# A change to a kernel

A Trainium2 kernel in Tile. Each change is traced through the code before it is run; then its result is given, and at the end why.

## The inputs

From the reference program:

~~~python
D_MODEL = 1024
BATCH = 1
SEQ = 1024
DEPTH = 1
D_MIX = 2 * D_MODEL
ATTN_WIDTH = D_MIX // 2
V_HEAD_DIM = 128
QK_HEAD_DIM = V_HEAD_DIM // 2
ATTN_HEADS = ATTN_WIDTH // V_HEAD_DIM
Q_WIDTH = ATTN_HEADS * 2 * QK_HEAD_DIM
K_WIDTH = ATTN_HEADS * 2 * QK_HEAD_DIM
V_WIDTH = ATTN_HEADS * V_HEAD_DIM
LRU_WIDTH = D_MIX - ATTN_WIDTH
LRU_BLOCKS = 8
LRU_BLOCK = LRU_WIDTH // LRU_BLOCKS
LRU_C = 8.0
CONV_WIDTH = 4
Q_BLOCK = 128
NORM_EPS = 1e-6
IN_SPLITS = (Q_WIDTH, K_WIDTH, V_WIDTH, ATTN_WIDTH, LRU_WIDTH, LRU_WIDTH)
D_IN_PROJ = sum(IN_SPLITS)
SPLIT_POINTS = tuple(int(v) for v in np.cumsum(IN_SPLITS)[:-1])
SSD_D_INNER = 1024
SSD_HEAD_DIM = 64
SSD_HEADS = SSD_D_INNER // SSD_HEAD_DIM
SSD_GROUPS = 2
SSD_STATE = 128
SSD_CONV = 4
SSD_CHUNK = 128
SSD_CONV_DIM = SSD_D_INNER + 2 * SSD_GROUPS * SSD_STATE
ATTN_HEAD_DIM = 128
ATTN_HEADS_PER_GROUP = 4
DILATED_GROUPS = ((128, 1), (512, 4), (2048, 16))
ATTN_WIDTH_2 = ATTN_HEADS_2 * ATTN_HEAD_DIM
EPS = 1e-6
def setup_inputs(seed=0):
    out = dict(first_inputs(seed))
    for name, value in second_inputs(seed + 1).items():
        if name != "x":
            out[name + "_2"] = value
    return out
def setup_inputs(seed=0):
    import zlib
    import numpy as np
    out = dict(_drawn_inputs(seed))
    spreads = {}
    factors = {'lambda_q1': 3.446,
     'lambda_q2': 8.0,
     'b_rgate': 8.0,
     'b_igate': 8.0,
     'b_ada_2': 3.487,
     'conv_b_2': 8.0,
     'd_skip_2': 8.0,
     'ssd_norm_w_2': 5.191,
     'q_norm_w_2': 8.0,
     'k_norm_w_2': 8.0,
     'pool_scale_2': 4.861}
    for name, (base, spread) in spreads.items():
        noise = np.random.default_rng([zlib.crc32(name.encode()), seed]).standard_normal(out[name].shape)
        drawn = base * np.exp(spread * noise) if base else spread * noise
        out[name] = __import__('jax').numpy.asarray(drawn.astype(out[name].dtype))
    for name, factor in factors.items():
        out[name] = (out[name] * factor).astype(out[name].dtype)
    return out
~~~

## The kernel

This version passes the check below. Parts that the changes do not touch are left out, as marked.

~~~python
import math
from contextlib import ExitStack
import numpy as np
import concourse.bass as bass
import concourse.tile as tile
from concourse import mybir
from concourse._compat import with_exitstack
from concourse.masks import make_identity
F32 = mybir.dt.float32
F32R = mybir.dt.float32r
AF = mybir.ActivationFunctionType
ALU = mybir.AluOpType
AX = mybir.AxisListType
P = 128
S = 1024
D = 1024
NT = S // P
# ... lines 18 to 33 left out
def tile_kernel(ctx, tc, A, out):
    nc = tc.nc
    dma = nc.sync.dma_start
    pool = ctx.enter_context(tc.tile_pool(name="sb", bufs=1))
    PS = []
    def psum_pool(name):
        if PS:
            PS.pop().close()
        PS.append(ExitStack())
        return PS[-1].enter_context(tc.tile_pool(name=name, bufs=1, space=bass.MemoryType.PSUM))
    psum = psum_pool("ps")
    dram = ctx.enter_context(tc.tile_pool(name="dr", bufs=1, space=bass.MemoryType.DRAM))
    BUFS = {"H": 16, "W": 16, "ex": 4, "ga": 2}
    def g(tag, name, dt=F32, shape=(P, 1024)):
        return pool.tile(list(shape), dt, name=name, tag=tag, bufs=BUFS[tag])
    def hslot(name, shape=(P, 1024)):
        return g("H", name, F32R, shape)
    def wt(name, dt=F32, shape=(P, 512)):
        return pool.tile(list(shape), dt, name=name, tag="wt", bufs=5)
# ... lines 53 to 57 left out
    def small(name, w=8, tag="sm"):
        if w > 8:
            return pool.tile([P, w], F32, name=name, tag="smx", bufs=2)
        return pool.tile([P, w], F32, name=name, tag=tag, bufs=SB[tag])
    ps_ring = [0, ("mm",)]
    def mm_ps(name):
# ... lines 64 to 69 left out
        return psum.tile([P, 512], F32, name=name, tag="mm", bufs=2)
    def s_ps(name):
        return psum.tile([P, 1024], F32, name=name, tag="s", bufs=2)
    def t_ps(name):
        return psum.tile([P, 512], F32, name=name, tag="t", bufs=2)
    def const(name, w, dt=F32):
        return pool.tile([P, w], dt, name=name, bufs=1)
    def load_w(src, kg, n, name="w"):
        wr = pool.tile([P, kg, n], F32, name=name + "r", tag="wr", bufs=2)
        dma(wr, src)
        wh = pool.tile([P, kg, n], F32R, name=name + "h", tag="wh", bufs=3)
        wl = pool.tile([P, kg, n], F32R, name=name + "l", tag="wl", bufs=3)
        split(wh, wl, wr)
        return wh, wl
    def split(hi, lo, src):
        nc.scalar.activation(hi, src, AF.Copy)
        nc.vector.tensor_tensor(lo, src, hi.bitcast(F32), op=ALU.subtract)
# ... lines 87 to 101 left out
    def stream(items, xh, xl, at=3):
        step, late = 0, []
        for load, hf, post in items:
            wh, wl = load()
# ... lines 106 to 119 left out
        for _, x in late:
# ... lines 121 to 128 left out
    def adv(gen, n):
        for _ in range(n):
            next(gen, None)
    def mm3(pp, sh, sl, mh, ml, first, last):
        nc.tensor.matmul(pp, sh, mh, start=first, stop=False)
        nc.tensor.matmul(pp, sh, ml, start=False, stop=False)
        nc.tensor.matmul(pp, sl, mh, start=False, stop=last)
# ... lines 136 to 140 left out
    ident = const("ident", P)
# ... lines 142 to 149 left out
    for hf in range(2):
        xn = []
        for tt in range(4):
            t = hf * 4 + tt
            xt = g("W", "xt")
# ... lines 155 to 169 left out
    def softplus(dst, z, T):
        e, r, r2, acc = T
# ... lines 172 to 181 left out
        nc.vector.tensor_tensor(acc, acc, r, op=ALU.mult)
        nc.vector.scalar_tensor_tensor(dst, z, 0.0, acc, op0=ALU.max, op1=ALU.add)
# ... lines 184 to 203 left out
    def load_split_H(src, kg, n, tag="H", name="wo"):
        wr = pool.tile([P, kg, n], F32, name=name + "r", tag="wr", bufs=2)
        dma(wr, src)
        wh, wl = g(tag, name + "h", F32R, (P, kg, n)), g(tag, name + "l", F32R, (P, kg, n))
        split(wh, wl, wr)
        return wh, wl
# ... lines 210 to 214 left out
    def ada(j, ta="W", tr="ga"):
        acc = g(ta, "ada")
        for k in range(8):
            wr = g(tr, "adar")
# ... lines 219 to 282 left out
    ps_ring[1] = ("mm", "s")
    for n in range(8):
        if n == 7:
            hd_f, hd_t = diff_heads(0)
            adv(hd_f, 64)
        wh, wl = load_w(A["w1t"][32 + n], 8, P, "wx")
        xl_ = g("ex", "xlru", F32, (P, 1028))
        nc.vector.memset(xl_[:, 0:3], 0.0)
        for hf in range(2):
            pp = proj_T(wh, wl, hh, hl, hf, "plx")
            nc.scalar.activation(xl_[:, 3 + hf * 512:3 + hf * 512 + 512], pp, AF.Copy)
        xc = g("W", "xc")
# ... lines 295 to 302 left out
        for hf in range(2):
# ... lines 304 to 312 left out
        rg, gi = g("W", "rg"), g("W", "gi")
        for q, dst, bias in ((0, rg, "b_r"), (1, gi, "b_i")):
            for hf in range(2):
                c = slice(hf * 512, hf * 512 + 512)
                ws = slice(q * P, q * P + P)
# ... lines 318 to 323 left out
        nc.scalar.activation(th, rg, AF.Tanh, scale=sp8[:, n:n + 1])
        nc.scalar.activation(rg, rg, AF.Exp, scale=nsp8[:, n:n + 1])
# ... lines 326 to 330 left out
        nc.vector.tensor_tensor(gi, gi, xc, op=ALU.mult)
        nc.vector.tensor_tensor(gi, gi, m2, op=ALU.mult)
        hs = g("W", "hs")
        nc.vector.tensor_tensor_scan(hs, rg, gi, 0.0, op0=ALU.mult, op1=ALU.add)
# ... lines 335 to 345 left out
    ps_ring[1] = ("mm",)
# ... lines 347 to 349 left out
    def front(T, i):
# ... lines 351 to 355 left out
        for e in range(2):
# ... lines 357 to 367 left out
            ex = g("ex", "exp")
# ... lines 369 to 378 left out
    def back(T, F, osb, oss, r0):
# ... lines 380 to 392 left out
        def prod(lo, n_, wth, wtl):
            for b in range(0, n_, P):
                vb = vt[lo // 512][:, b // P]
                nc.tensor.matmul(po[:, 0:256], wth[:, b:b + P], vb, start=lo + b == 0, stop=False)
                nc.tensor.matmul(po[:, 0:P], wtl[:, b:b + P], vb[:, 0:P], start=False, stop=lo + b + P == ext)
# ... lines 398 to 407 left out
        t3 = w1("t3")[:, 0:P]
        nc.scalar.activation(t3, oc, AF.Square, scale=r[:, 0:1], accum_out=oss[:, ii:ii + 1])
# ... lines 410 to 417 left out
        pt = t_ps("oT")
# ... lines 419 to 425 left out
    def w_out_lru():
        W, Y = [[], []], {}
        def unit(t, hf):
            c = slice(hf * 512, hf * 512 + 512)
            yh, yl = Y[t]
            pp = mm_ps("pwo")
            for k in range(8):
                wh, wl = W[hf][k // 2]
# ... lines 434 to 441 left out
        for hf in range(2):
            for kp in range(4):
                wr = pool.tile([P, 2, 512], F32, name="wor", tag="wr", bufs=2)
                dma(wr, A["w_out"][8 + 2 * kp:10 + 2 * kp, :, 0, hf * 512:hf * 512 + 512].rearrange("k p f -> p k f"))
                wh, wl = (hslot("woh", (P, 2, 512)) for _ in range(2))
                split(wh, wl, wr)
                W[hf].append((wh, wl))
# ... lines 449 to 451 left out
        for hf in range(2):
            for t in range(3):
                yield from unit(t, hf)
        for t in range(3, NT):
            load_y(t)
            for hf in range(2):
                yield from unit(t, hf)
    NONE = iter(())
    bk, fin = NONE, NONE
    for h in range(8):
        T = hd_t
        if h < 7:
            hd_f, hd_t = diff_heads(h + 1)
        else:
            hd_f = w_out_lru()
        ga = g("ga", "gat")
        dma(ga, ga_dr[h])
        for i in range(8):
            if i % 4 == 0:
                osb = wt("osb")
                acc = (osb, small("oss", 4, "sl"), small("r0", 4, "sl"))
            adv(bk, 1)
            F = front(T, i)
            adv(hd_f, 4)
            adv(bk, 1)
            adv(hd_f, 4)
            adv(bk, 1)
            if i % 4 == 1:
                adv(fin, 2)
            if i % 4 == 0 and h + i:
                fin = finish(*pend)
                adv(fin, 1)
            bk = back(T, F, *acc)
            if i % 4 == 3:
                pend = (h, ga, i // 4, *acc)
    adv(hd_f, 4)
    adv(bk, 1)
    adv(hd_f, 2)
    adv(bk, 1)
    adv(hd_f, 2)
    adv(bk, 1)
    adv(hd_f, 4)
    fin = finish(*pend)
    adv(fin, 1)
    adv(hd_f, 8)
    adv(fin, 1)
    ps_ring[1] = ("mm", "s")
    adv(hd_f, 200)
    def to_hT(xns, t0, dh, dl, s_, b_):
        for kp in range(4):
            pt = t_ps("hT")
            for q in range(2):
                for i in range(2):
                    nc.tensor.transpose(pt[:, q * 256 + i * P:q * 256 + i * P + P],
                                        xns[i][:, (kp * 2 + q) * P:(kp * 2 + q) * P + P], ident)
            for q in range(2):
# ... lines 508 to 510 left out
                nc.scalar.activation(dh[k][:, c], pq, AF.Identity, scale=s_[:, k:k + 1], bias=b_[:, k:k + 1])
# ... lines 512 to 514 left out
    W = [load_split_H(A["w_out"][k], 1, 1024, "W") for k in range(8)]
    pg = g("ga", "pg")
# ... lines 517 to 520 left out
    for t in range(NT):
        yh, yl = load_w(yA_dr[t // 4][:, :, (t % 4) * P:(t % 4) * P + P], 8, P, "y")
        pps = [mm_ps("pwo") for _ in range(2)]
        out_rows(pps, yh, yl, W, 8)
# ... lines 525 to 527 left out
        yp = g("ex", "yp")
        dma(yp, yp_dr[t])
        xt = g("ga", "xt")
        dma(xt, A["x"][t * P:(t + 1) * P, :])
        for hf in range(2):
            c = slice(hf * 512, hf * 512 + 512)
            nc.vector.tensor_tensor(yp[:, c], yp[:, c], pps[hf], op=ALU.add)
        xn = g("ex", "xn")
        ss = small("ss", 1)
        nc.scalar.activation(xn, yp, AF.Square, accum_out=ss)
        rs = rstd_of(ss, D, 1, "n1")
        nc.vector.scalar_tensor_tensor(yp, yp, rs, pg, op0=ALU.mult, op1=ALU.mult)
        nc.vector.tensor_tensor(yp, yp, xt, op=ALU.add)
        dma(x1_dr[t], yp)
        ss2 = small("ss", 1)
        nc.scalar.activation(xn, yp, AF.Square, accum_out=ss2)
        rs2 = rstd_of(ss2, D, 1, "n2")
        nc.vector.tensor_scalar(xn, yp, rs2, None, op0=ALU.mult)
        xns.append(xn)
# ... lines 547 to 549 left out
    s2, b2, g2 = const("s2", 8), const("b2", 8), const("g2", 8)
# ... lines 551 to 554 left out
    hconv = vec[:, o_:o_ + 60]
    nc.vector.tensor_scalar(hconv, hconv, 0.5, None, op0=ALU.mult)
    xs_dr = [dram.tile([P, 8, P], F32, name=f"xs{c}") for c in range(8)]
    zs_dr = [dram.tile([P, 4, 256], F32, name=f"zs{c}") for c in range(8)]
    ys_dr = dram.tile([P, 8, S], F32, name="ys")
    th_dr = [dram.tile([P, S], F32, name=f"th{m}") for m in range(24)]
    g1_dr = dram.tile([P, D], F32, name="g1")
    BC = [g("W", "BC", F32, (P, 4, 256)) for _ in range(4)]
    ada_n = {}
    def xbc(m):
        wh, wl = load_w(A["w2x"][m], 8, P, "wx2")
        xl_ = g("ex", "xlru", F32, (P, 1028))
        nc.vector.memset(xl_[:, 0:3], 0.0)
        for hf in range(2):
            pp = proj_T(wh, wl, h2h, h2l, hf, "px2")
            nc.scalar.activation(xl_[:, 3 + hf * 512:3 + hf * 512 + 512], pp, AF.Copy)
            yield xl_
    first = [xbc(m) for m in (8, 9)]
    for x in first:
        next(x)
    to_hT(*turn)
    for m in (8, 9, 10, 11, 0, 1, 2, 3, 4, 5, 6, 7):
        if m in (8, 9):
            xl_ = next(first[m - 8])
        else:
            _, xl_ = xbc(m)
        xc = g("ga", "xc2")
        nc.vector.tensor_scalar(xc, xl_[:, 3:1027], hconv[:, 36 + m:37 + m], hconv[:, 48 + m:49 + m],
                                op0=ALU.mult, op1=ALU.add)
        for j in range(3):
            nc.vector.scalar_tensor_tensor(xc, xl_[:, j:j + 1024], hconv[:, j * 12 + m:j * 12 + m + 1], xc,
                                           op0=ALU.mult, op1=ALU.add)
        th = g("ex", "th2")
        nc.scalar.activation(th, xc, AF.Tanh)
        if m >= 8:
            for q in range(4):
                c = slice(q * 256, q * 256 + 256)
                nc.vector.scalar_tensor_tensor(BC[q][:, m - 8], th[:, c], 1.0, xc[:, c], op0=ALU.add, op1=ALU.mult)
        else:
            nc.vector.scalar_tensor_tensor(xc, th, 1.0, xc, op0=ALU.add, op1=ALU.mult)
            if m in (0, 2, 4, 6):
                j = {0: 3, 2: 4, 4: 5, 6: 2}[m]
                ada_n[j] = ada(j, "W", "W")
            if m in (2, 4, 6):
                j = {2: 3, 4: 4, 6: 5}[m]
                ada_cols(ada_n[j], j, {3: b2, 4: s2, 5: g2}[j])
            for hf in range(2):
                pt = t_ps("xsT")
                for q in range(4):
                    nc.tensor.transpose(pt[:, q * P:q * P + P], xc[:, hf * 512 + q * P:hf * 512 + q * P + P], ident)
                xo = wt("xo")
                nc.scalar.activation(xo, pt, AF.Copy)
# ... lines 607 to 610 left out
    bro = g("ga", "brow")
    dma(bro[0:1], A["b_ada_row"][2048:3072].unsqueeze(0))
    nc.vector.tensor_tensor(ag[0:1], ag[0:1], bro[0:1], op=ALU.add)
    for hf in range(2):
        c = slice(hf * 512, hf * 512 + 512)
        pp = t_ps("pg1")
        nc.tensor.matmul(pp, ones, ag[:, c], start=True, stop=True)
        go = wt("g1o")
        nc.scalar.activation(go, pp, AF.Copy, scale=0.5)
# ... lines 620 to 623 left out
    for zb in range(4):
        if zb == 0:
            wz = []
            for kk in range(4):
                wr = pool.tile([P, 2, 272], F32, name="wz0", tag="wr", bufs=2)
                dma(wr, A["w2z0"][kk])
                tg = "W"
                w0h, w0l = g(tg, "wz0h", F32R, (P, 2, 272)), g(tg, "wz0l", F32R, (P, 2, 272))
                split(w0h, w0l, wr)
                for j in range(2):
                    wz.append((w0h[:, j], w0l[:, j]))
            nn = 272
        else:
            nn = 256
            wz = []
            for kh in range(2):
                a, b = load_w(A["w2z"][zb - 1, kh], 4, 256, "wz")
                for j in range(4):
                    wz.append((a[:, j], b[:, j]))
        for t in range(NT):
            pp = mm_ps("pz")
            tc_ = slice(t * P, t * P + P)
            for k in range(8):
                mm3(pp[:, 0:nn], h2h[k][:, tc_], h2l[k][:, tc_], wz[k][0], wz[k][1], k == 0, k == 7)
            zt, zo = w1("zt"), w1("zo")
            nc.scalar.activation(zt, pp[:, 0:256], AF.Tanh, scale=0.5)
# ... lines 650 to 653 left out
    tmpx = g("ex", "dtt", F32, (P, 8, P))
    softplus(dt, dt, [tmpx[:, i] for i in range(4)])
    Aneg = small("Aneg", 16)
# ... lines 657 to 661 left out
    pa = t_ps("pac")
# ... lines 663 to 669 left out
    pr = t_ps("pacT")
    nc.tensor.transpose(pr[:, 0:P], acum, ident)
    acr = w1("acr")
    nc.vector.tensor_copy(acr[:, 0:P], pr[:, 0:P])
    ac_dr = dram.tile([8, 2, 8, P], F32, name="acT")
# ... lines 675 to 677 left out
    def gate_tile(m):
        wh, wl = load_w(A["w2g"][m], 8, P, "wgt")
        for hf in range(2):
            pp = mm_ps("pgt")
            c = slice(hf * 512, hf * 512 + 512)
            for k in range(KD):
                mm3(pp, wh[:, k], wl[:, k], h2h[k][:, c], h2l[k][:, c], k == 0, k == KD - 1)
            to = gt("gto")
            nc.scalar.activation(to, pp, AF.Tanh, scale=0.5)
            dma(th_dr[m][:, c], to)
    ps_ring[1] = ("mm",)
    st = g("W", "st")
    sth = stl = None
    def ssd_end(c, yv, rs):
# ... lines 692 to 694 left out
        yT = g("ga", "yT", F32, (P, 8, P))
        for kh in range(2):
            pt = t_ps("ysT")
            for k in range(4):
                nc.tensor.transpose(pt[:, k * P:k * P + P], yv[:, (kh * 4 + k) * P:(kh * 4 + k) * P + P], ident)
# ... lines 700 to 702 left out
    end = None
    for c in range(8):
        q, o = c // 2, (c % 2) * P
        xs = g("ex", "xs", F32, (P, 16, 64))
        dma(xs.rearrange("p h e -> p (h e)"), xs_dr[c].rearrange("p a b -> p (a b)"))
        zs = g("ga", "zs")
        dma(zs, zs_dr[c].rearrange("p a b -> p (a b)"))
        ch = slice(c * 16, c * 16 + 16)
        X = g("ex", "X", F32, (P, 16, 64))
        nc.vector.tensor_tensor(X, xs, bc_h(dt[:, ch], 64), op=ALU.mult)
        XHL = [g("W", "XHL", F32R, (P, 8, 2, 64)) for _ in range(2)]
        for gg in range(2):
            hs_ = slice(gg * 8, gg * 8 + 8)
            nc.scalar.activation(XHL[gg][:, :, 0], X[:, hs_], AF.Copy)
# ... lines 717 to 725 left out
        pt = t_ps("pcb")
# ... lines 727 to 738 left out
        for gg in range(2):
# ... lines 740 to 764 left out
            if c < 7:
# ... lines 766 to 770 left out
                else:
                    s3 = st[:, gc].rearrange("p (h e) -> p h e", h=8)
# ... lines 773 to 783 left out
        end = (c, yv, rs)
# ... lines 785 to 791 left out
    def dilated_heads(hd):
# ... lines 793 to 816 left out
        def qk_post(z):
            col = qsc if z == 0 else V("k_norm")
            raws = []
            def post(pp, hf):
# ... lines 821 to 829 left out
                def late():
# ... lines 831 to 838 left out
                    yield
# ... lines 840 to 842 left out
                    nc.vector.scalar_tensor_tensor(sq, raw, col, sq, op0=ALU.mult, op1=ALU.mult)
                    yield
                    split(perm_out(QK[z][0], hf), perm_out(QK[z][1], hf), perm_in(sq))
                return late()
            return post
        def items():
            tc.keep_in_program_order(nc.scalar.preload_act_table_set("natural_log_exp_and_others"))
            for j, post in ((12 + hd, qk_post(0)), (24 + hd, qk_post(1)), (hd, v_post)):
                yield from halves(lambda j=j: load_w(A["w2h"][j], 8, P, "wq2"), post)
        return items, VT, QK
    def merge(j, ot):
        os_ = [ot]
        for i in range(2):
            o_ = g("ex", "og", F32, (P, 8, 130))
            dma(o_, og_dr[i][j].rearrange("(b p) f -> p b f", p=P))
            os_.append(o_)
        ns = [o_[:, :, 128] for o_ in os_]
        ls = [o_[:, :, 129] for o_ in os_]
        mn, den, tm_ = small("mn"), small("den"), small("tmm")
# ... lines 862 to 864 left out
        for i in range(3):
            e_ = small("E")
            E.append(e_)
# ... lines 868 to 879 left out
        yield
        for hf in range(2):
            pt = t_ps("yaT")
            for tt in range(4):
                nc.tensor.transpose(pt[:, tt * P:tt * P + P], ot[:, hf * 4 + tt, 0:P], ident)
            yo = wt("yo")
            nc.scalar.activation(yo, pt, AF.Copy)
# ... lines 887 to 889 left out
    def all_heads():
        for hd in ORDER:
            items, VT, QK = dilated_heads(hd)
            heads[hd] = (VT, QK)
            yield from items()
        yield from u_items()
    us = []
    def u_post(pp, hf):
        if hf == 0:
            us.append(g("W", "u"))
        nc.scalar.activation(us[-1][:, hf * 512:hf * 512 + 512], pp, AF.Copy)
    def u_items():
        for i in range(8):
            yield from halves(lambda i=i: load_w(A["w2u"][i], 8, P, "wu"), u_post)
    psum = psum_pool("psc")
    hd_f = stream(all_heads(), h2h, h2l, 6)
    adv(hd_f, 48)
    def front2(hd, b, s, bias, ot):
        gi = hd // 4
        (qh, ql), (kh, kl) = heads[hd][1]
        two = (gi == 0 and b > 0) or (gi == 1 and b % 2 == 1)
        n_ = 256 if two else P
        kb0 = b - 1 if two else b
# ... lines 913 to 919 left out
        nc.vector.tensor_tensor_reduce(se, se, bias[:, 256 - n_:256], -1.0, -NEG,
                                       op0=ALU.add, op1=ALU.min, accum_out=nm)
        ex = w1("ex2")
        nc.scalar.activation(ex[:, 0:n_], se, AF.Exp, bias=nm, scale=-1.0, accum_out=ot[:, b, 129:130])
        return n_, kb0, ex
    def back2(hd, b, s, ot, F):
        n_, kb0, ex = F
        VT = heads[hd][0]
        pt, po = s[:, 256:256 + n_], s[:, 0:256]
        for kk in range(0, n_, P):
            nc.tensor.transpose(pt[:, kk:kk + P], ex[:, kk:kk + P], ident)
        wth, wtl = w1("wth2", F32R), w1("wtl2", F32R)
        split(wth[:, 0:n_], wtl[:, 0:n_], pt)
        yield
# ... lines 934 to 941 left out
        gi, j = hd // 4, hd % 4
        if gi == 1:
# ... lines 944 to 946 left out
        if gi == 2:
# ... lines 948 to 950 left out
        if gi == 0:
            pend.append((hd, ot))
    pend, flight, mg = [], [], NONE
    for hd in ORDER:
        bias = gt("bias", F32, (P, 256))
        dma(bias, A["bias2"][:, hd])
        ot = g("ex", "ot", F32, (P, 8, 130))
        for b in range(8):
            sb_ = psum.tile([P, 512], F32, name="s2", tag="b", bufs=4)
            flight.append(back2(hd, b, sb_, ot, front2(hd, b, sb_, bias, ot)))
            adv(hd_f, 2)
            if len(flight) > 1:
                adv(flight[-2], 1)
            adv(hd_f, 2)
            if len(flight) > 2:
                adv(flight.pop(0), 1)
            if b == 2 and pend:
                mg = merge(*pend.pop())
                adv(mg, 1)
            if b == 5:
                adv(mg, 1)
            adv(hd_f, 2)
    adv(flight[-1], 1)
    for x in flight:
        adv(x, 1)
    mg = merge(*pend.pop())
    adv(mg, 1)
    psum = psum_pool("psd")
    ps_ring[1] = ("mm", "s")
    pool_h, pool_l = [], []
    invc = const("invc", 16)
    dma(invc, A["invc"])
    for gi in range(4):
        w = 2 << gi
        wm = [pool.tile([P, 2, 256], d_, name="wm", tag="wt", bufs=5) for d_ in (F32, F32R, F32R)]
        dma(wm[0], A["w_mix"][gi])
        split(wm[1], wm[2], wm[0])
        pooled = us[gi * 2:gi * 2 + 2]
        for u in pooled:
            pads = [g("ex", "up", F32, (P, 1040)) for _ in range(min(gi + 1, 2))]
            for p_ in pads:
                nc.vector.memset(p_[:, 0:16], 0.0)
            cur = pads[0]
            nc.vector.tensor_copy(cur[:, 16:17], u[:, 0:1])
            nc.vector.tensor_tensor(cur[:, 17:1040], u[:, 1:1024], u[:, 0:1023], op=ALU.add)
            for j in range(1, gi + 1):
                nx = pads[j % 2]
                nc.vector.tensor_tensor(nx[:, 16:1040], cur[:, 16:1040], cur[:, 16 - (1 << j):1040 - (1 << j)], op=ALU.add)
                cur = nx
            nc.vector.scalar_tensor_tensor(cur[:, 16:16 + w - 1], cur[:, 16:16 + w - 1], float(w), invc[:, 0:w - 1],
                                           op0=ALU.mult, op1=ALU.mult)
            nc.vector.scalar_tensor_tensor(u, cur[:, 16:1040], 1.0 / w, u, op0=ALU.mult, op1=ALU.subtract)
        adv(hd_f, 32)
        if gi == 0:
            adv(mg, 1)
        for _ in range(2):
            tg = "W" if gi < 3 else "H"
            pool_h.append(g(tg, "plh", F32R))
            pool_l.append(g(tg, "pll", F32R))
        for hf in range(2):
            c = slice(hf * 512, hf * 512 + 512)
            ph = []
            for i in range(2):
                a, b = gt("ph", F32R), gt("pl", F32R)
                split(a, b, pooled[i][:, c])
                ph.append((a, b))
            for i in range(2):
                pp = t_ps("pmx")
                ws = slice(i * P, i * P + P)
                for k in range(2):
                    mm3(pp, wm[1][:, k, ws], wm[2][:, k, ws], ph[k][0], ph[k][1], k == 0, k == 1)
                m = gi * 2 + i
                nc.scalar.activation(pool_h[m][:, c], pp, AF.Copy, scale=V("pool_scale", m))
                nc.vector.scalar_tensor_tensor(pool_l[m][:, c], pp, V("pool_scale", m),
                                               pool_h[m][:, c].bitcast(F32), op0=ALU.mult, op1=ALU.subtract)
    def load_res(src, tag):
        wr = pool.tile([P, S], F32, name="resr", tag="wr", bufs=2)
        dma(wr, src)
        a, b = g(tag, "resh", F32R), g(tag, "resl", F32R)
        split(a, b, wr)
        return a, b
    mix_dr = [dram.tile([P, S], F32, name=f"mixa{m}") for m in range(8)]
    mixb_dr = [dram.tile([P, S], F32, name=f"mixb{m}") for m in range(8)]
    mixf_dr = dram.tile([P, 8, S], F32, name="mixf")
    def mixing(m, gate, pps, src, dst=None):
        sg = g("ga", "sg")
        dma(sg, th_dr[gate * 8 + m])
        mx = g("ex", "mx")
        if src is not None:
            dma(mx, src)
        for hf in range(2):
            c = slice(hf * 512, hf * 512 + 512)
            if src is None:
                nc.vector.scalar_tensor_tensor(mx[:, c], sg[:, c], 1.0, pps[hf], op0=ALU.add, op1=ALU.mult)
            else:
                nc.vector.scalar_tensor_tensor(sg[:, c], sg[:, c], 1.0, pps[hf], op0=ALU.add, op1=ALU.mult)
                nc.vector.tensor_tensor(mx[:, c], mx[:, c], sg[:, c], op=ALU.add)
        if dst is not None:
            dma(dst, mx)
        return mx
    def proj_res(wk, xh, xl, name):
        pps = []
        for hf in range(2):
            pp = mm_ps(name)
            c = slice(hf * 512, hf * 512 + 512)
            n_ = len(xh)
            for k in range(n_):
                mm3(pp, wk[k][0], wk[k][1], xh[k][:, c], xl[k][:, c], k == 0, k == n_ - 1)
            pps.append(pp)
        return pps
    for m in range(8):
        wh, wl = load_w(A["w_po"][m], 8, P, "wpo")
        pps = proj_res([(wh[:, k], wl[:, k]) for k in range(8)], pool_h, pool_l, "ppo")
        mixing(m, 2, pps, None, mix_dr[m])
        if m == 1:
            ya = [load_res(ya_dr[j], "H") for j in range(4)]
        if m == 3:
            ys = [load_res(ys_dr[:, k], "W" if k % 2 else "H") for k in range(4)]
    for mp in range(4):
        wh, wl = load_w(A["w_ao"][mp], 4, 256, "wao")
        for i in range(2):
            ws = slice(i * P, i * P + P)
            pps = proj_res([(wh[:, k, ws], wl[:, k, ws]) for k in range(4)], [x[0] for x in ya],
                           [x[1] for x in ya], "pao")
            mixing(mp * 2 + i, 1, pps, mix_dr[mp * 2 + i], mixb_dr[mp * 2 + i])
        ys.append(load_res(ys_dr[:, 4 + mp], "W"))
    for m in range(8):
        wh, wl = load_w(A["w_so"][m], 8, P, "wso")
        pps = proj_res([(wh[:, k], wl[:, k]) for k in range(8)], [x[0] for x in ys],
                       [x[1] for x in ys], "pso")
# ... lines 1081 to 1087 stand in the diff
    def to_raw(xns, t0):
        for kp in range(4):
            if kp % 2 == 0:
                s = s_ps("hT")
            pt = s[:, kp % 2 * 512:kp % 2 * 512 + 512]
            for q in range(2):
                for i in range(2):
                    nc.tensor.transpose(pt[:, q * 256 + i * P:q * 256 + i * P + P],
                                        xns[i][:, (kp * 2 + q) * P:(kp * 2 + q) * P + P], ident)
            for q in range(2):
                k = kp * 2 + q
                nc.scalar.activation(raw3[k][:, t0 * P:t0 * P + 256], pt[:, q * 256:q * 256 + 256], AF.Identity,
                                     scale=s2[:, k:k + 1], bias=b2[:, k:k + 1])
    def part(name, k, src, tag):
        x = g(tag, "h3p", F32R, (P, 2, 512))
        split(x[:, 0], x[:, 1], src)
        h3[name, k] = x
    xns, turn = [], None
    for t in range(NT):
        tc_ = slice(t * P, t * P + P)
        wr = pool.tile([P, 8, P], F32, name="mxtr", tag="wr", bufs=2)
        dma(wr[:, 0:7], mixf_dr[:, 0:7, tc_])
        yh = pool.tile([P, 8, P], F32R, name="mxth", tag="wh", bufs=3)
        yl = pool.tile([P, 8, P], F32R, name="mxtl", tag="wl", bufs=3)
        split(yh[:, 0:7], yl[:, 0:7], wr[:, 0:7])
        split(yh[:, 7], yl[:, 7], mx7[:, tc_])
        pps = [mm_ps("pw2") for _ in range(2)]
        out_rows(pps, yh, yl, W2, 8)
        if turn is not None:
            to_raw(*turn)
            turn = None
            if t == 4:
                for k in range(4):
                    part("b11", k, raw3[k][:, 0:512], "H")
                for k in range(4):
                    part("b21", k, raw3[4 + k][:, 0:512], "H")
        xt = g("ga", "x1t")
        dma(xt, x1_dr[t])
        for hf in range(2):
            c = slice(hf * 512, hf * 512 + 512)
# ... lines 1128 to 1134 stand in the diff
        rs = rstd_of(ss, D, 1, "n3")
        nc.vector.tensor_scalar(xn, xt, rs, None, op0=ALU.mult)
        xns.append(xn)
# ... lines 1138 to 1144 stand in the diff
            ra, rb = (g("ga", "wf", F32, (P, 2, 512)) for _ in range(2))
        else:
            ra, rb = (pool.tile([P, 2, 512], F32, name="wf", tag="wr", bufs=2) for _ in range(2))
        dma(ra, A["w_ff1"][n, :, 0:2])
        dma(rb, A["w_ff1"][n, :, 2:4])
        a11, a12, a21, a22 = ra[:, 0], ra[:, 1], rb[:, 0], rb[:, 1]
        cnt = [0]
        def part_w(src):
            tg = ("wh", "wl")[cnt[0] % 2]
            cnt[0] += 1
            x = pool.tile([P, 2, 512], F32R, name="wfp", tag=tg, bufs=3)
            split(x[:, 0], x[:, 1], src)
            return x
        def prod(src, b):
            w = part_w(src)
            bank = mm_ps("pf1")
            for k in range(4):
                ks = slice(k * P, k * P + P)
                x = h3[b, k]
                mm3(bank, w[:, 0, ks], w[:, 1, ks], x[:, 0], x[:, 1], k == 0, k == 3)
            return bank
        tt = nc.vector.tensor_tensor
        o1, o2 = g("ex", "hid1"), g("ex", "hid2")
        c11, c12, c21, c22 = (o[:, i * 512:i * 512 + 512] for o in (o1, o2) for i in range(2))
        def square(o):
            nc.scalar.activation(o, o, AF.Relu)
            nc.scalar.activation(o, o, AF.Square)
        nc.scalar.activation(c12, prod(a11, "b11"), AF.Copy)
        tt(c11, c12, prod(a12, "b21"), op=add)
        square(c11)
        yield
# ... lines 1176 to 1255 stand in the diff
    A = {}
    def cols(v):
        return np.asarray(v).reshape(-1, P).T
    def tm(w, m0, m1):
        K = w.shape[0]
        w = w[:, m0 * P:m1 * P]
        return np.ascontiguousarray(w.reshape(K // P, P, m1 - m0, P).transpose(2, 1, 0, 3))
    parts = {
        "pre_g": cols(f["pre_norm_g"][0]), "conv_w": cols(f["conv_w"][0]), "conv_b": cols(f["conv_b"][0]),
        "b_r": cols(f["b_rgate"][0]), "b_i": cols(f["b_igate"][0]), "lru_lam": cols(f["lru_lambda"][0]),
        "subln": cols(f["subln_g"][0]),
        "c": cols(f["c_2"][0]), "b_ada": cols(f["b_ada_2"][0]), "n1": cols(f["norm1_w_2"][0]),
        "n2": cols(f["norm2_w_2"][0]), "conv_w2": cols(f["conv_w_2"][0]), "conv_b2": cols(f["conv_b_2"][0]),
        "dt_bias": np.broadcast_to(f["dt_bias_2"][0], (P, 16)), "a_log": np.broadcast_to(f["a_log_2"][0], (P, 16)),
        "d_skip": np.broadcast_to(f["d_skip_2"][0], (P, 16)), "ssd_norm": cols(f["ssd_norm_w_2"][0]),
# ... lines 1271 to 1273 left out
    A["lam4"] = np.broadcast_to(np.concatenate([f[k][0] for k in ("lambda_q1", "lambda_k1", "lambda_q2", "lambda_k2")]),
                                (P, 256))
    vec = np.zeros((P, NVEC), np.float32)
    for n, v in parts.items():
# ... lines 1278 to 1282 left out
    A["w_out"] = np.ascontiguousarray(f["w_out"][0].reshape(16, P, 1, 1024))
# ... lines 1284 to 1286 left out
    A["w_ri"] = np.concatenate([f["w_rgate"][0], f["w_igate"][0]], axis=2)
    A["cmask"] = np.where(np.arange(P)[None, :] <= np.arange(P)[:, None], 0.0, NEG).astype(np.float32)
    w2 = f["w_in_2"][0]
    def tok(w, n, kg):
        return np.ascontiguousarray(w.reshape(8 // kg, kg, P, n).transpose(0, 2, 1, 3))
    A["w2x"] = tm(w2[:, 1024:2560], 0, 12)
    A["w2z0"] = tok(np.concatenate([w2[:, 0:256], w2[:, 2560:2576]], axis=1), 272, 2)
    A["w2z"] = np.stack([tok(w2[:, i * 256:(i + 1) * 256], 256, 4) for i in (1, 2, 3)])
    A["w2h"] = np.concatenate([tm(w2[:, o:o + 1536], 0, 12) for o in (5648, 2576, 4112)])
    A["w2u"] = tm(w2[:, 7184:8208], 0, 8)
    A["w2g"] = tm(w2[:, 8208:11280], 0, 24)
    A["w_mix"] = np.ascontiguousarray(f["w_pool_mix_2"][0].reshape(4, 2, P, 256).transpose(0, 2, 1, 3))
    A["w_po"] = tm(f["w_pool_out_2"][0], 0, 8)
    A["w_so"] = tm(f["w_ssd_out_2"][0], 0, 8)
    A["w_ao"] = np.ascontiguousarray(f["w_attn_out_2"][0].reshape(4, P, 4, 256).transpose(2, 1, 0, 3))
# ... lines 1302 to 1308 stand in the diff
    A["bias2"] = alibi_tables()
    return A
def alibi_tables():
    def pow2(k):
        start = 2.0 ** (-8.0 / k)
        return [start ** (i + 1) for i in range(k)]
    slopes = np.sort(np.asarray(pow2(8) + pow2(16)[0::2][:4], np.float32))[::-1].reshape(3, 4)
    i = np.arange(P)[:, None]
    j = np.arange(256)[None, :]
    rel = i + P - j
    t = np.zeros((P, 12, 256), np.float32)
    for g_, dil in enumerate((1, 4, 16)):
        for h in range(4):
# ... lines 1322 to 1325 left out
            t[:, g_ * 4 + h] = np.where(ok, -slopes[g_, h] * (r * dil).astype(np.float32), np.float32(NEG))
    return t
def kernel(**inputs):
    import concourse.bacc as bacc
    from concourse.bass_utils import run_bass_kernel_spmd
    arrays = {f"in_{n}_dram": np.ascontiguousarray(a) for n, a in pack(inputs).items()}
    nc = bacc.Bacc("TRN2", target_bir_lowering=False, num_devices=1)
    A = {}
    for n, a in arrays.items():
        A[n[3:-5]] = nc.dram_tensor(n, a.shape, mybir.dt.from_np(a.dtype), kind="ExternalInput").ap()
    out = nc.dram_tensor("out_0_dram", (S, D), F32, kind="ExternalOutput").ap()
# ... lines 1337 to 1339 left out
    return r.results[0]["out_0_dram"].reshape(1, S, D)
~~~

## The check

Each version is built for the chip and then run in the instruction-level simulator with its race detector on. The run must end, and the outputs must be finite and agree with the reference within bounds. A version can fail by a data race, a semaphore race, a deadlock, NaN or inf, wrong values, a read of memory that it has not written, or a refusal by the build. The simulator fills memory that was never written with NaN and refuses most reads of bytes that still belong to an earlier tile. Tile gives a tile its slot at its first write; tiles of one tag take their slots in the order in which the code first writes them, while other ready work may be reordered; a deadlock over slots is found when the kernel is built.

## Change 1, to the kernel above

~~~diff
--- before.py
+++ after.py
@@ -1081,7 +1081,7 @@
         mx7 = mixing(m, 0, pps, mixb_dr[m], mixf_dr[:, m] if m < 7 else None)
     g1b = g("ga", "g1b")
     dma(g1b, g1_dr)
-    x2_dr = [dram.tile([P, D], F32, name=f"x2_{t}") for t in range(NT)]
+    x2_dr = dram.tile([P, NT, D], F32, name="x2")
     W2 = [load_split_H(A["w_out2"][k], 1, 1024, "H" if k < 4 else "W") for k in range(8)]
     raw3 = [g("W", "raw3") for k in range(8)]
     h3 = {}
@@ -1128,7 +1128,7 @@
             tm_ = wt("tmx")
             nc.vector.tensor_tensor(tm_, pps[hf], g1b[:, c], op=ALU.mult)
             nc.vector.tensor_tensor(xt[:, c], xt[:, c], tm_, op=ALU.add)
-        dma(x2_dr[t], xt)
+        dma(x2_dr[:, t], xt)
         xn = g("ex", "xn")
         ss = small("ss", 1)
         nc.scalar.activation(xn, xt, AF.Square, accum_out=ss)
@@ -1138,7 +1138,8 @@
         if t % 2 == 1:
             turn = (xns, t - 1)
             xns = []
-    hid_dr = [dram.tile([P, S], F32, name=f"hid{n}") for n in range(32)]
+    PARTS = ("b11", "t3", "t2", "t1", "b21", "b22", "t4")
+    hid_dr = [{p: dram.tile([P, 4, 512], F32, name=f"hid{j}{p}") for p in PARTS} for j in range(4)]
     sub, add = ALU.subtract, ALU.add
     def ff1(n):
         if n % 2:
@@ -1176,80 +1177,186 @@
         s3 = gt("s3")
         tt(s3, a11, a21, op=sub)
         tt(a21, a21, a22, op=add)
+        nc.scalar.activation(c22, prod(a21, "t1"), AF.Copy)
+        yield
         tt(a11, a21, a11, op=sub)
         tt(c12, c12, prod(a11, "t2"), op=add)
+        yield
         tt(c21, c12, prod(s3, "t3"), op=add)
-        p5 = prod(a21, "t1")
-        tt(c12, c12, p5, op=add)
-        tt(c22, c21, p5, op=add)
+        tt(c12, c12, c22, op=add)
+        tt(c22, c21, c22, op=add)
         square(c22)
+        yield
         tt(a12, a12, a11, op=sub)
         tt(c12, c12, prod(a12, "b22"), op=add)
         square(c12)
-        dma(hid_dr[2 * n], o1)
+        o3, o4 = g("W", "hid3"), g("W", "hid4")
+        t1, t2, t3, t4 = (o[:, i * 512:i * 512 + 512] for o in (o3, o4) for i in range(2))
+        tt(t1, c12, c11, op=sub)
+        tt(t3, c22, c12, op=sub)
+        tt(t2, c22, t1, op=sub)
+        yield
         tt(c21, c21, prod(a22, "t4"), op=sub)
         square(c21)
-        dma(hid_dr[2 * n + 1], o2)
+        tt(t4, t2, c21, op=sub)
+        for p, x in zip(PARTS, (c11, t3, t2, t1, c21, c22, t4)):
+            dma(hid_dr[n // 4][p][:, n % 4], x)
         yield
     ps_ring[1] = ("mm", "t", "s")
     first = [ff1(n) for n in range(2)]
-    for x in first:
-        next(x)
+    def step():
+        for x in first:
+            next(x)
+    step()
     to_raw(*turn)
     tt = nc.vector.tensor_tensor
-    for k in range(4):
-        a, b = raw3[k], raw3[4 + k]
-        l_, h_ = slice(0, 512), slice(512, 1024)
+    l_, h_ = slice(0, 512), slice(512, 1024)
+    lows, tops = raw3[:4], raw3[4:]
+    for k, (a, b) in enumerate(zip(lows, tops)):
         tt(a[:, l_], a[:, h_], a[:, l_], op=sub)
         part("t1", k, a[:, l_], "H")
+    step()
+    for k, (a, b) in enumerate(zip(lows, tops)):
         tt(a[:, l_], b[:, h_], a[:, l_], op=sub)
         part("t2", k, a[:, l_], "W")
-    for k in range(4):
-        a, b = raw3[k], raw3[4 + k]
+    step()
+    for k, (a, b) in enumerate(zip(lows, tops)):
         tt(a[:, h_], b[:, h_], a[:, h_], op=sub)
         part("t3", k, a[:, h_], "W")
+    step()
+    for k, (a, b) in enumerate(zip(lows, tops)):
         part("b22", k, b[:, h_], "H")
         tt(b[:, l_], a[:, l_], b[:, l_], op=sub)
-    for k in range(4):
-        part("t4", k, raw3[4 + k][:, l_], "W")
-    for n in range(16):
-        x = first[n] if n < 2 else ff1(n)
-        adv(x, 2)
-    ps_ring[1] = ("mm", "s")
-    facc = [g("W", "facc") for _ in range(8)]
-    def fa(m, hf):
-        return facc[m][:, hf * 512:hf * 512 + 512]
-    for j in range(8):
-        hd = []
+    step()
+    for k, b in enumerate(tops):
+        part("t4", k, b[:, l_], "W")
+    step()
+    for n in range(2, 16):
+        adv(ff1(n), 6)
+    psum = psum_pool("psf")
+    acc = {}
+    def two(tag, name, dt=F32):
+        if tag in BUFS:
+            return [g(tag, name, dt, (P, 2, 512)) for _ in range(2)]
+        return [pool.tile([P, 2, 512], dt, name=name, tag=tag, bufs={"wr": 2, "wh": 3, "wl": 3}[tag]) for _ in range(2)]
+    def parts(src):
+        r = []
+        for h in range(2):
+            r.append([pool.tile([P, 2, 512], F32R, name="wfp", tag=t_, bufs=3) for t_ in ("wh", "wl")])
+            split(*r[h], src[h])
+        return r
+    def hid_parts(j, p):
+        r = []
+        for h in range(2):
+            hr = g("ex", "hidr", F32, (P, 2, 512))
+            dma(hr, hid_dr[j][p][:, 2 * h:2 * h + 2])
+            r.append([g("H", "hidp", F32R, (P, 2, 512)) for _ in range(2)])
+            split(*r[h], hr)
+        return r
+    def products(j):
+        a11, a12, a21, a22 = (two(t_, "wf2") for t_ in ("ga", "wr", "W", "W"))
+        for x, m, k in ((a11, 0, 0), (a12, 0, 1), (a21, 1, 0), (a22, 1, 1)):
+            for h in range(2):
+                dma(x[h], A["w_ff2"][j, m, k, :, 2 * h:2 * h + 2])
+        def each(d, x, y, op):
+            for h in range(2):
+                tt(d[h], x[h], y[h], op=op)
+        yield "b11", parts(a11), hid_parts(j, "b11")
+        each(a11, a11, a21, sub)
+        yield "t3", parts(a11), hid_parts(j, "t3")
+        each(a11, a22, a11, sub)
+        yield "t2", parts(a11), hid_parts(j, "t2")
+        each(a21, a21, a22, add)
+        yield "t1", parts(a21), hid_parts(j, "t1")
+        yield "b21", parts(a12), hid_parts(j, "b21")
+        each(a12, a12, a11, sub)
+        yield "b22", parts(a12), hid_parts(j, "b22")
+        yield "t4", parts(a22), hid_parts(j, "t4")
+    def residual(m0, hf):
+        x = [g("H", "x2t", F32, (P, 4, 2, P)) for _ in range(2)]
+        for i in range(2):
+            m = (m0 + 2 * i) * P
+            dma(x[i].rearrange("p q a f -> p q (a f)"), x2_dr[:, hf * 4:hf * 4 + 4, m:m + 2 * P])
+        return [x[i // 2][:, :, i % 2] for i in range(4)]
+    def store(c, m0, hf):
         for i in range(4):
-            hr = g("ex", "hidr")
-            dma(hr, hid_dr[j * 4 + i])
-            a, b = g("H", "hdh", F32R), g("H", "hdl", F32R)
-            split(a, b, hr)
-            hd.append((a, b))
-        for mp in range(4):
-            wh, wl = load_w(A["w_ff2"][j, mp], 4, 256, "wf2")
-            for i in range(2):
-                m = mp * 2 + i
-                ws = slice(i * P, i * P + P)
-                pps = proj_res([(wh[:, k, ws], wl[:, k, ws]) for k in range(4)], [x[0] for x in hd],
-                               [x[1] for x in hd], "pf2")
-                for hf in range(2):
-                    if j == 0:
-                        nc.scalar.activation(fa(m, hf), pps[hf], AF.Copy)
-                    else:
-                        nc.vector.tensor_tensor(fa(m, hf), fa(m, hf), pps[hf], op=ALU.add)
-                    if j == 7:
-                        nc.vector.tensor_scalar(fa(m, hf), fa(m, hf), g2[:, m:m + 1], None, op0=ALU.mult)
-                        x2t = wt("x2t")
-                        for q in range(4):
-                            dma(x2t[:, q * P:q * P + P], x2_dr[hf * 4 + q][:, m * P:m * P + P])
-                        pt = t_ps("fT")
-                        for q in range(4):
-                            nc.tensor.transpose(pt[:, q * P:q * P + P], fa(m, hf)[:, q * P:q * P + P], ident)
-                        nc.vector.tensor_tensor(x2t, x2t, pt, op=ALU.add)
-                        dma(out[hf * 512:hf * 512 + 512, m * P:m * P + P].rearrange("(q p) f -> p q f", p=P),
-                            x2t.rearrange("p (q f) -> p q f", q=4))
+            m, x = m0 + i, x2[m0, hf][i]
+            pt = psum.tile([P, 2, 512], F32, name="fT", tag="q", bufs=4)[:, 0]
+            for q in range(4):
+                nc.tensor.transpose(pt[:, q * P:q * P + P], c[i][:, q * P:q * P + P], ident)
+            tt(x, x, pt.rearrange("p (q f) -> p q f", q=4), op=add)
+            dma(out[hf * 512:hf * 512 + 512, m * P:m * P + P].rearrange("(q p) f -> p q f", p=P), x)
+            yield
+    def merge4(d, x, y, op):
+        for i in range(4):
+            tt(d[i], x[i], y[i], op=op)
+    def scaled(d, m0):
+        for i in range(4):
+            nc.scalar.activation(d[i], d[i], AF.Copy, scale=g2[:, m0 + i:m0 + i + 1])
+    def scaled_sum(d, x, col, m0):
+        for i in range(4):
+            nc.vector.scalar_tensor_tensor(d[i], x[i], col[:, m0 + i:m0 + i + 1], d[i], op0=ALU.mult, op1=add)
+    ng2 = small("ng2")
+    nc.vector.tensor_scalar(ng2, g2, -1.0, None, op0=ALU.mult)
+    todo = [(j, p) for j in range(4) for p in PARTS]
+    gens = [products(j) for j in range(4)]
+    ahead = next(gens[0])
+    stores, x2 = [], {}
+    def flush():
+        for _ in stores.pop(0):
+            pass
+    for n, (j, p) in enumerate(todo):
+        _, w, x = ahead
+        if n + 1 < len(todo):
+            ahead = next(gens[todo[n + 1][0]])
+        qs = [psum.tile([P, 2, 512], F32, name="q", tag="q", bufs=4) for _ in range(2)]
+        end = n + 1 == len(todo)
+        for k, m in [(k, m) for m in range(4) for k in range(4)] if end else [(k, m) for k in range(4) for m in range(4)]:
+            ks = slice(m * P, m * P + P)
+            mm3(qs[m // 2][:, m % 2], w[k // 2][0][:, k % 2, ks], w[k // 2][1][:, k % 2, ks],
+                x[k // 2][0][:, k % 2], x[k // 2][1][:, k % 2], k == 0, k == 3)
+            if end and (m, k) in ((0, 3), (2, 3)):
+                flush()
+        if j == 0:
+            acc[p] = [wt("acc") for _ in range(4)] if p == "t4" else [t_[:, h] for t_ in two("W", "acc") for h in range(2)]
+        ps = [qs[m // 2][:, m % 2] for m in range(4)]
+        A_ = acc[p]
+        if j == 0:
+            for m in range(4):
+                nc.scalar.activation(A_[m], ps[m], AF.Copy)
+            continue
+        if j < 3 or p in ("b11", "t3", "t2", "t1"):
+            merge4(A_, A_, ps, add)
+        if j < 3:
+            continue
+        if p == "b11":
+            for c in ((4, 1), (0, 0), (0, 1), (4, 0)):
+                x2[c] = residual(*c)
+            merge4(acc["b21"], acc["b21"], A_, add)
+            scaled(acc["b21"], 0)
+        elif p == "t2":
+            merge4(A_, A_, acc["b11"], add)
+        elif p == "t1":
+            merge4(acc["t3"], acc["t3"], acc["t2"], add)
+            merge4(acc["b22"], acc["b22"], acc["t2"], add)
+        elif p == "b21":
+            scaled_sum(A_, ps, g2, 0)
+            stores.append(store(A_, 0, 0))
+            merge4(acc["b22"], acc["b22"], acc["t1"], add)
+            scaled(acc["b22"], 0)
+            merge4(acc["t4"], acc["t3"], acc["t4"], sub)
+            scaled(acc["t4"], 4)
+        elif p == "b22":
+            flush()
+            scaled_sum(A_, ps, g2, 0)
+            stores.append(store(A_, 0, 1))
+            merge4(acc["t1"], acc["t1"], acc["t3"], add)
+            scaled(acc["t1"], 4)
+            stores.append(store(acc["t1"], 4, 1))
+        elif p == "t4":
+            scaled_sum(A_, ps, ng2, 4)
+            stores.append(store(A_, 4, 0))
+    flush()
     PS.pop().close()
 def pack(inp):
     f = {k: np.asarray(v) for k, v in inp.items()}
@@ -1302,7 +1409,7 @@
     A["w_out2"] = np.ascontiguousarray(f["w_out_2"][0].reshape(8, P, 1, 1024))
     A["w_ff1"] = np.ascontiguousarray(f["w_ff1_2"][0].reshape(2, 4, P, 16, 2, P).transpose(3, 2, 4, 0, 1, 5)
                                       .reshape(16, P, 4, 512))
-    A["w_ff2"] = np.ascontiguousarray(f["w_ff2_2"][0].reshape(8, 4, P, 4, 256).transpose(0, 3, 2, 1, 4))
+    A["w_ff2"] = np.ascontiguousarray(f["w_ff2_2"][0].reshape(4, 4, 2, P, 2, 512).transpose(0, 4, 2, 3, 1, 5))
     A["b_ada_row"] = f["b_ada_2"][0]
     A["cst"] = np.triu(np.ones((P, P), np.float32))
     A["invc"] = np.broadcast_to((1.0 / np.arange(1, 17, dtype=np.float32)).astype(np.float32), (P, 16))
~~~

### Trace

1. The diff, hunk by hunk.
 - `x2_dr` becomes one DRAM tile [P, NT, D] and is stored per `t`.
 - `hid_dr` becomes four dicts of seven DRAM tiles [P, 4, 512].
 - `ff1` goes from two yields to six and gains two tag "W" tiles, `hid3` and `hid4`.
 - The preparation of `raw3` is cut into loops with `step()` between them, driving two generators in lockstep. Parts t1 and b22 use tag "H"; t2, t3 and t4 use tag "W".
 - The second feed-forward is rewritten as seven products per `j`. It has a new PSUM pool "psf" (tag "q", 4 buffers of [P, 2, 512]) and uses tags ga, wr, W, wh, wl, ex, H and wt.
 - The host layout of `w_ff2` changes to (4, 2, 2, P, 4, 512).

2. `x2_dr[:, t]` is [P, 1024], the shape of `xt`. `residual` reads `x2_dr[:, hf*4:hf*4+4, m:m+2*P]`, with m at most 6*128 = 768 and end 1024. All eight `t` are written by `dma(x2_dr[:, t], xt)` before those reads are traced, and Tile tracks the tile. This closes.

3. Do the yields in `ff1` match the drives? The six yields follow c11, the t1 product, the t2 product, `square(c22)`, `tt(t2, c22, t1, op=sub)`, and the stores. There are six `step()` calls: one before `to_raw`, then one each after the t1, t2, t3, b22 and t4 parts. Each stage reads only parts traced before it. `adv(ff1(n), 6)` covers n = 2 to 15. Closed for data order; slots are separate.

4. Does the algebra of the new partial values hold? t1 = c12 - c11, t3 = c22 - c12, t2 = c22 - t1 and t4 = t2 - c21 all read values after `square`. c11 was squared in stage 1, c22 in stage 4, c12 in stage 5 and c21 in stage 6 before `t4`. c22 holds the raw t1 product until `tt(c22, c21, c22, op=add)`, and `tt(c12, c12, c22, op=add)` reads it before that. This closes.

5. Tag "H" around the token loop: `load_split_H` makes two tiles per k, so W2 with k < 4 takes 8. The parts b11 and b21, made at t == 4, take 8 more, which makes 16. t1 (4) and b22 (4) come after the last `out_rows`, which releases the 8 tiles of W2. Total 16 = `BUFS["H"]`, so this holds.

6. Tag "W" in the same stretch: W2 with k = 4 to 7 takes 8, and `raw3` takes 8, total 16 = `BUFS["W"]`. After t = 7 the 8 slots of W2 come free. Part t2 takes 4 and part t3 takes 4, and live tiles are again raw3 8 + t2 4 + t3 4 = 16.

7. In the b22 loop, `tt(b[:, l_], a[:, l_], b[:, l_], op=sub)` is the last read of each `lows` tile. Their other halves were last read by `part("t3", k, a[:, h_], "W")` and by the t1 and t2 work. So four W slots come free: live are tops 4 + t2 4 + t3 4 = 12.

8. The fifth `step()` comes next, before part t4. In each of the two generators it runs `o3, o4 = g("W", "hid3"), g("W", "hid4")` and first writes both: `tt(t1, c12, c11, op=sub)` writes o3, and `tt(t3, c22, c12, op=sub)` writes o4. Two generators give four tiles. Live W tiles: 12 + 4 = 16.

9. Then comes `part("t4", k, b[:, l_], "W")` with k = 0. It asks for a seventeenth W tile through `x = g(tag, "h3p", F32R, (P, 2, 512))`, first written by `split(x[:, 0], x[:, 1], src)`. Which of the sixteen can be released before it?
 - The t2 and t3 parts: `prod(..., "t2")` and `prod(..., "t3")` read them for n = 2 to 15, which are traced later. Not free.
 - `tops`: the last read of `tops[0]` is this same split from `b[:, l_]`, and `tops[1]` to `tops[3]` are read by the following t4 parts. Not free.
 - `hid3` and `hid4` of n = 0 and 1: the last reads are the stores `dma(hid_dr[n // 4][p][:, n % 4], x)` in stage six. t4 of the second tile is also written there, by `tt(t4, t2, c21, op=sub)`.

10. Could stage six run before the t4 parts? Its `tt(c21, c21, prod(a22, "t4"), op=sub)` reads `h3["t4", k]` for all four k, and c21 feeds `t4`, whose store releases `hid4`. The stores of t1 and t2 do not depend on c21. Step 9 therefore needs a correction: `hid3` holds only t1 and t2, while t3 and t4 are in `hid4`. The reads of `hid3` are `tt(t4, t2, c21, op=sub)` and its two stores. The first of these reads t2 and c21, and c21 waits on the t4 product. So `hid3` too is held until all four t4 parts exist, and the correction changes nothing.

11. Can reordering rescue it? Tiles of one tag are first written in code order, so the `hid` tiles of both generators precede t4 part 0 and hold the four slots that `lows` gave up. In the earlier version `ff1` took no W tile, and t4 fitted into those slots: 8 + 4 + 4 - 4 + 4 = 16. Now the demand is 17 at k = 0, with every holder waiting on part t4 directly or through stage six. The redefinition of `BUFS` would have to be in an unprinted line; the printed `BUFS = {"H": 16, "W": 16, "ex": 4, "ga": 2}` governs.

12. Other tags in the lockstep: `hid1` and `hid2` of two generators use 4 "ex" = 4. n = 0 uses the "wr" pair and n = 1 the "ga" pair, 2 each. The last tokens' `xn` and `xt` are consumed before or in `to_raw`, and `mx7` after t = 7, so these fit.

13. Would the build refuse something while tracing? "psf" takes 4 x 4 KiB = 16 KiB of PSUM per partition, the whole 8 banks, and `psum_pool` closes the former pool first. Each `qs[m // 2][:, m % 2]` is exactly one 2 KiB bank, which fits the one-bank limit for a matmul output that the Trainium skill's PSUM page gives. `merge4(A_, A_, ps, add)` has one PSUM input per VectorE instruction. `scaled_sum` does as well, with `col` in SBUF. No GpSimd or DMA operand is in PSUM. `small("ng2")` is 8 wide and written from `g2` before use.

14. Shapes of the later phase: `A["w_ff2"][j, m, k, :, 2*h:2*h+2]` is [P, 2, 512], matching `two`. `hid_dr[j][p][:, 2*h:2*h+2]` is the same. `x[i // 2][:, :, i % 2]` is [P, 4, P], matching `pt.rearrange(...)`. Nothing here fails earlier than the slot cycle.

15. Weighing: the cycle in tag "W" is independent of timing. t4 part 0 waits for a slot; tops wait for the t4 parts; the `hid` tiles wait for stage six, which waits for all t4 parts. It is met while slots are assigned, before any value is computed, and no operand rule is seen to break first. The forecast is a deadlock over slots, found at the build.

Verdict before the run: it deadlocks (chance of passing: 4 in 100).

### Result

The version deadlocked.

~~~text
DeadlockException: Deadlock detected!
Tile wf_22885 (needed by I-22887, InstDMACopy from kernel.py::1149) is waiting for a slot of tag 'ga' of pool 'sb' (bufs=2); all of that tag's slots are held by wf_22579, wf_22580.
Tile h3p_22360 (needed by I-22361, InstActivation from kernel.py::85) is waiting for a slot of tag 'W' of pool 'sb' (bufs=16); all of that tag's slots are held by h3p_22185, h3p_22189, h3p_22193, h3p_22197, h3p_22237, h3p_22241, h3p_22245, h3p_22249, hid3_22330, hid3_22355, hid4_22331, hid4_22356, raw3_21284, raw3_21285, raw3_21286, raw3_21287.
Tile wfp_22506 (needed by I-22507, InstActivation from kernel.py::85) is waiting for a slot of tag 'wh' of pool 'sb' (bufs=3); all of that tag's slots are held by wfp_22372, wfp_22399, wfp_22471.
Tile wf_22733 (needed by I-22735, InstDMACopy from kernel.py::1150) is waiting for a slot of tag 'wr' of pool 'sb' (bufs=2); all of that tag's slots are held by wf_22427, wf_22732.
If the tiles on a line above must be live at the same time, raise bufs= for their tag or give some of them another tag.
  line 1444, in kernel: with tile.TileContext(nc) as tc:
~~~

## Trying a fix

Steps 8 to 11 found this: `h3p_22360` is t4 part 0, and the sixteen W holders are eight `h3p`, two `hid3`, two `hid4` and four `raw3`. The ga, wh and wr lines follow behind. The first writes of `hid3`/`hid4` must come after the t4 parts.

~~~diff
--- before.py
+++ after.py
@@ -1191,4 +1191,5 @@
         tt(c12, c12, prod(a12, "b22"), op=add)
         square(c12)
+        yield
         o3, o4 = g("W", "hid3"), g("W", "hid4")
         t1, t2, t3, t4 = (o[:, i * 512:i * 512 + 512] for o in (o3, o4) for i in range(2))
@@ -1196,5 +1197,4 @@
         tt(t3, c22, c12, op=sub)
         tt(t2, c22, t1, op=sub)
-        yield
         tt(c21, c21, prod(a22, "t4"), op=sub)
         square(c21)
~~~

The t4 parts now take the four slots of `lows`: tops 4 + t2 4 + t3 4 + t4 4 = 16. Their splits free `tops`, whose slots serve the four `hid` tiles. There are still six yields, and c11, c12 and c22 stay unchanged until read. Later W demand is 12 accumulators + 4 weight tiles = 16. The risks are an unseen slot order in the second feed-forward, where wh and wl have only three buffers, and the numerical bounds. Chance of passing: 82 in 100.

The patched version passed the check.

The pass confirms the slot order, and with it the PSUM layout and numbers of the new second feed-forward; the patched version was not run on a chip. The patch cures the fault for the check. It gives up tracing the three `hid` subtractions before the t4 parts. "must come after the t4 parts" is too strong: another tag with free slots, or more W slots if SBUF has room, would also break the cycle.

## Why change 1 failed

The rule that decides the case is the task's statement of Tile: a tile takes its slot at its first write, and tiles of one tag are first written in code order, so a later tile of the tag cannot go ahead of an earlier one. A slot comes back only after its holder's last use. Before the change `ff1` wrote no tile of tag "W", so the slots that the low `raw3` tiles gave up went straight to the t4 parts.

On a chip. The build stops while the instructions are being ordered, so no program exists and nothing reaches a chip.

The trace in hindsight. The forecast was right. The count of twelve live tiles in step 7 and steps 8 and 9 decided it, and they hold. One clause of step 7 is false: the t2 work does not read the high halves of the `lows` tiles, because `tt(a[:, l_], b[:, h_], a[:, l_], op=sub)` reads the low half of `a` and the high half of `b`. The last reads of those high halves are in `part("t3", k, a[:, h_], "W")`. The count of slots stays the same.

Step 10 is false where it says "The reads of `hid3` are `tt(t4, t2, c21, op=sub)` and its two stores": `tt(t2, c22, t1, op=sub)` also reads t1 in `hid3`, so four instructions read it. That one runs in stage five and does not alter the finding. Step 10 is also wrong that step 9 needs a correction: step 9 names the stores in stage six as the last reads of both tiles and places t4 in the second, and both statements are true.

The doubt in step 11 about `BUFS` in an unprinted line is settled by "bufs=16" in the message. The failing run stopped before any value was computed; the pass of the patched version, which leaves the lines of steps 13 and 14 as they were, agrees with the PSUM and layout checks there.

To carry over. When a change adds tiles of a tag or moves their first writes, for example by advancing a generator early, count that tag's live tiles at each first write in code order. Where the count exceeds the slots, check whether the last use of every holder needs the waiting tile, directly or through other instructions.
